# A change to a kernel

A Trainium2 kernel in raw Bass for eight cores. Each change is traced through the code before it is run; then its result is given, and at the end why.

## The inputs

From the reference program:

~~~python
D_MODEL = 1024
BATCH = 1
SEQ = 2048
DEPTH = 1
CONV_WIDTH = D_MODEL
CONV_K = 3
MLA_HEADS = 8
QK_NOPE = 128
QK_ROPE = 64
V_HEAD = 128
Q_LORA = 384
KV_LORA = 256
MLA_WIDTH = MLA_HEADS * V_HEAD
ROPE_THETA = 10000.0
Q_BLOCK = 128
EPS = 1e-6
_SEGMENTS = [CONV_WIDTH, CONV_WIDTH, CONV_WIDTH, CONV_WIDTH,
             Q_LORA, KV_LORA, QK_ROPE, MLA_WIDTH,
             D_MODEL, D_MODEL]
N_IN = int(sum(_SEGMENTS))
SPLIT_POINTS = [int(v) for v in np.cumsum(_SEGMENTS)[:-1]]
kernel_name = "hybrid_conv_mla_gated_merge"
_drawn_inputs = setup_inputs
def setup_inputs(seed: int = 0) -> dict:
    key = jax.random.key(seed)
    ks = jax.random.split(key, 20)
    f32 = jnp.float32
    def w(k, shape, fan_in):
        return jax.random.normal(k, shape, f32) * (fan_in ** -0.5)
    def gain(k, shape):
        return 1.0 + 0.01 * jax.random.normal(k, shape, f32)
    x = jax.random.normal(ks[0], (BATCH, SEQ, D_MODEL), f32)
    c = jax.random.normal(ks[1], (BATCH, D_MODEL), f32)
    positions = jnp.broadcast_to(jnp.arange(SEQ, dtype=jnp.int32)[None, :], (BATCH, SEQ))
    return {
        "x": x,
        "c": c,
        "positions": positions,
        "w_ada": w(ks[2], (DEPTH, D_MODEL, 3 * D_MODEL), D_MODEL) * 0.1,
        "b_ada": 0.01 * jax.random.normal(ks[3], (DEPTH, 3 * D_MODEL), f32),
        "g_pre": gain(ks[4], (DEPTH, D_MODEL)),
        "w_in": w(ks[5], (DEPTH, D_MODEL, N_IN), D_MODEL),
        "conv_w": w(ks[6], (DEPTH, CONV_K, CONV_WIDTH), CONV_K),
        "w_conv_out": w(ks[7], (DEPTH, CONV_WIDTH, D_MODEL), CONV_WIDTH),
        "g_q": gain(ks[8], (DEPTH, Q_LORA)),
        "w_uq": w(ks[9], (DEPTH, Q_LORA, MLA_HEADS * (QK_NOPE + QK_ROPE)), Q_LORA),
        "g_kv": gain(ks[10], (DEPTH, KV_LORA)),
        "w_ukv": w(ks[11], (DEPTH, KV_LORA, MLA_HEADS * (QK_NOPE + V_HEAD)), KV_LORA),
        "w_mla_out": w(ks[12], (DEPTH, MLA_WIDTH, D_MODEL), MLA_WIDTH),
        "w_out": w(ks[13], (DEPTH, D_MODEL, D_MODEL), D_MODEL),
        "g_post": gain(ks[14], (DEPTH, D_MODEL)),
    }
def setup_inputs(seed=0):
    import zlib
    import numpy as np
    out = dict(_drawn_inputs(seed))
    spreads = {}
    factors = {'b_ada': 5.474,
     'g_pre': 8.0,
     'g_q': 22.993,
     'w_uq': 6.15,
     'g_kv': 24.445,
     'w_ukv': 3.416,
     'w_mla_out': 3.444,
     'g_post': 64.0}
    for name, (base, spread) in spreads.items():
        noise = np.random.default_rng([zlib.crc32(name.encode()), seed]).standard_normal(out[name].shape)
        drawn = base * np.exp(spread * noise) if base else spread * noise
        out[name] = __import__('jax').numpy.asarray(drawn.astype(out[name].dtype))
    for name, factor in factors.items():
        out[name] = (out[name] * factor).astype(out[name].dtype)
    return out
~~~

## The kernel

This version passes the check below. Parts that the changes do not touch are left out, as marked.

~~~python
from contextlib import ExitStack
import numpy as np
import concourse.bass as bass
from concourse import mybir
CORES = 8
P = 128
SEQ, D = 2048, 1024
KD = D // P
SB = SEQ // P
RUN = P // CORES
OWN = SB * RUN
TB = OWN // P
CONV_K = 3
# ... lines 14 to 20 stand in the diff
KQ, KL = Q_LORA // P, KV_LORA // P
KVW = KV_LORA + ROPE
EPS = 1e-6
ROPE_THETA = 10000.0
SCALE = float((NOPE + ROPE) ** -0.5)
MASKED = -3.0e38
CH = 512
# ... lines 28 to 33 left out
AX = mybir.AxisListType
C_BADA = 0
C_GPRE = C_BADA + 3 * KD
# ... lines 37 to 40 left out
N_CST = C_ROW + 1
ROUND = 12582912.0
def _parts(x, bits, n):
    out = []
    for _ in range(n - 1):
# ... lines 46 to 48 left out
        out.append(float(p))
# ... lines 50 to 52 left out
TURN_STEPS = 2 + 2 * len(TWO_PI)
TAB_STEPS = 2 + 2 * TURN_STEPS + 1
# ... lines 55 to 79 stand in the diff
    if tile is not None and tile not in W_TILES:
        W_TILES.append(tile)
        TILES.append(tile)
    UNITS.append((kind, i, W_TILES.index(tile) if tile is not None else None))
def _plan():
    w1 = 0
    for j in range(KQ):
# ... lines 87 to 89 left out
        for kind in "vcbz":
# ... lines 91 to 97 left out
    for kind in ("ga", "ya", "zz", "gb"):
# ... lines 99 to 130 left out
    half = HEADS // 2
# ... lines 132 to 144 left out
TILE_AT = {t: s for s, t in enumerate(TILES)}
W_AT = {t: j for j, t in enumerate(W_TILES)}
LAST_USE = {}
for _n, (_, _, _j) in enumerate(UNITS):
    if _j is not None:
        LAST_USE[_j] = _n
# ... lines 151 to 155 left out
def tile_width(t):
    kind = t[0]
    if kind in ("uq", "qr"):
        return 2 * Q_LORA
    return 1024
# ... lines 161 to 200 left out
def attention_steps():
    steps = [("scores", -1, i) for i in range(len(CHUNKS[0]))]
    late = []
    for u in range(len(A_UNITS)):
        n_s = len(CHUNKS[u + 1]) if u + 1 < len(A_UNITS) else 0
        done = late
# ... lines 207 to 224 left out
for _s, _n in TURNS.items():
    if _s[0] == "turn":
        P_LAST[_s[1]] = max(P_LAST.get(_s[1], 0), _n)
def build(nc, xo, xtok, pos, cst, crow, gkv, invf, hmask, wada, xall, xt, w1, kvw, uq, qr, uk, uv, mo, wo, out):
    with ExitStack() as ctx:
        sem = lambda name: ctx.enter_context(nc.semaphore(name))
        sems = lambda name, n: [sem(f"{name}{i}") for i in range(n)]
        psum = ctx.enter_context(nc.psum_tensor("psum", [P, 8, CH], F32))
        base = (nc.sbuf_base + 63) // 64 * 64
        def at(name, kib, shape, dt=F32):
            return nc.alloc_sbuf_tensor_at(name, [P] + list(shape), dt, offset=base + int(kib * 1024))
        ones = at("ones", 0, [P])
        ident = at("ident", 0.5, [P])
        ident_b = at("ident_b", 1, [P], BF16)
        mask_b = at("mask_b", 1.25, [P], BF16)
        consts = at("consts", 1.5, [N_CST])
        ada = at("ada", 1.8125, [3 * KD])
        a_col = at("a_col", 1.90625, [KD])
        g_col = at("g_col", 1.9375, [KD])
        scale_b = at("scale_b", 2.78125, [KD])
# ... lines 245 to 251 left out
        half_mask = at("half_mask", 2.65625, [HALO])
        cos_t = at("cos_t", 2.8125, [TABLE, HALF])
        sin_t = at("sin_t", 5.0625, [TABLE, HALF])
        gkv_row = at("gkv_row", 7.3125, [KV_LORA])
# ... lines 256 to 263 left out
        R = 13.5625
        raw = at("raw", R, [RAW, 1024])
        R += 16
# ... lines 267 to 273 stand in the diff
        pt_hi = at("pt_hi", R + 16, [3, CH], F32R)
        pt_lo = at("pt_lo", R + 22, [3, CH], F32R)
        gate_b2 = at("gate_b2", R + 8, [KD, OWN])
        x_own = at("x_own", R, [TB, D])
        o_fin = at("o_fin", R + 16, [TB, D])
        R += 28
        qn_hi = at("qn_hi", R, [KQ, OWN], F32R)
        qn_lo = at("qn_lo", R + 3, [KQ, OWN], F32R)
        r_q = at("r_q", R + 6, [2, OWN])
# ... lines 283 to 291 stand in the diff
        qd_lo = at("qd_lo", R + 8, [HEADS, OWN], F32R)
        o_lat = at("o_lat", R, [KL, HEADS, SB, RUN])
# ... lines 294 to 296 left out
        pos_i = at("pos_i", R, [TABLE], I32)
        pos_f = at("pos_f", R + 0.125, [TABLE])
        inv_f = at("inv_f", R + 0.25, [HALF])
        ang = at("ang", R + 1, [TABLE, HALF])
        turns = at("turns", R + 3.5, [TABLE, HALF])
        part = at("part", R + 6, [TABLE, HALF])
        s_half = at("s_half", R + 8.5, [TABLE, HALF])
        iota_f = at("iota_f", R + 11, [P])
        lat = at("lat", R + 20, [8, KVW])
        v_t = at("v_t", R + 20, [2, EXT])
        u_t = at("u_t", R + 22.25, [2, SB, RUN + PAD])
# ... lines 308 to 326 stand in the diff
        R += 6
# ... lines 328 to 351 stand in the diff
        kT_lo = at("kT_lo", R + 16, [KL, SEQ], F32R)
        kn_hi = at("kn_hi", R + 32, [SB, KV_LORA], F32R)
        kn_lo = at("kn_lo", R + 48, [SB, KV_LORA], F32R)
# ... lines 355 to 365 left out
        sq_o = at("sq_o", R, [2, CH])
        m_a_d = nc.dram_tensor("m_a_d", (P, KD, OWN), F32)
        zgate_d = nc.dram_tensor("zgate_d", (P, KD, OWN), F32)
# ... lines 369 to 375 stand in the diff
        ma_out = sem("ma_out")
        zg_out = sem("zg_out")
# ... lines 378 to 386 left out
        sq_ready = sem("sq_ready")
        sqs_ready = sem("sqs_ready")
        ss_ready = sem("ss_ready")
        ro_step = sem("ro_step")
        ro_root = sem("ro_root")
        ada_done = sem("ada_done")
# ... lines 393 to 404 stand in the diff
        stat_done = sem("stat_done")
        st_step = sem("st_step")
        st_root = sem("st_root")
        whi = sem("whi")
        wlo = sem("wlo")
# ... lines 410 to 413 left out
        p_full = sem("p_full")
        p_free = sems("p_free", 8)
        u_act = sem("u_act")
# ... lines 417 to 447 left out
        f_free = sems("f_free", 8)
# ... lines 449 to 460 left out
        def bank(n):
            return psum[:, n % 8, :]
        def wait_free(eng, n):
            eng.wait_ge(p_free[n % 8], n // 8 + 1)
        def free(ins, n):
            ins.then_inc(p_free[n % 8], 1)
# ... lines 467 to 476 stand in the diff
        def w_buffer_free(eng, j):
            f = j - W_FINAL - RING_F
# ... lines 479 to 486 stand in the diff
                eng.wait_ge(f_full, (f + 1) * HEADS // 2)
            elif f < 2 + KD:
                eng.wait_ge(f_full, HEADS + f - 1)
            else:
                eng.wait_ge(wo_used, f - 2 - KD + 1)
        def tile_in(eng, t):
# ... lines 493 to 499 stand in the diff
            for m in range(n, -1, -1):
# ... lines 501 to 507 stand in the diff
            if kind in ("v", "z", "zz", "kt", "q", "qrt", "qt"):
                ACT_UNITS[n] = len(ACT_UNITS) + 1
        @blk.sync
# ... lines 511 to 540 stand in the diff
                else:
                    load(TILE_AT[t])
            sp.dma_start(half_mask[:], hmask.to_broadcast([P, HALO])).then_inc(pos_in, 16)
            sp.dma_start(pos_i[:], pos).then_inc(pos_in, 16)
            sp.dma_start(inv_f[:], invf.to_broadcast([P, HALF])).then_inc(pos_in, 16)
            sp.dma_start(gkv_row[:], gkv.to_broadcast([P, KV_LORA])).then_inc(pos_in, 16)
            for s, t in enumerate(TILES):
                if s < START:
# ... lines 549 to 556 stand in the diff
                    for j in range(KD):
                        wait_free(sp, unit("ya", j))
                        wait_free(sp, unit("zz", j))
                    sp.dma_start(m_a_d.ap(), m_a[:]).then_inc(ma_out, 16)
                    sp.dma_start(zgate_d.ap(), zgate[:]).then_inc(zg_out, 16)
                if t == ("xt", 4):
                    for j in range(KD):
                        wait_free(sp, unit("gb", j))
                    sp.dma_start(gate_b_d.ap(), gate_b[:]).then_inc(gb_out, 16)
                if t == ("mo", 0):
                    sp.wait_ge(p_full, unit("q", HEADS - 1) + 1)
                    sp.wait_ge(zg_out, 16)
                    sp.dma_start(zgate2[:], zgate_d.ap()).then_inc(zg_in, 16)
                if t == ("mo", 1):
                    sp.wait_ge(s_full, len(CHUNK_N))
                    sp.wait_ge(ma_out, 16)
                    sp.dma_start(m_a2[:], m_a_d.ap()).then_inc(ma_in, 16)
                    sp.wait_ge(t_full, P_LAST[len(A_UNITS) - 2] + 1)
                    sp.wait_ge(gb_out, 16)
# ... lines 576 to 584 left out
        def subtract(eng, out_, x, hi):
            return eng.tensor_tensor(out_, x, hi.bitcast(F32), ALU.subtract)
        def latents(heads, late):
            blocks = slice(OL_EARLY, SB) if late else slice(0, OL_EARLY)
            cols = slice(blocks.start * RUN, blocks.stop * RUN)
            return (o_lat[:, :, heads, blocks].rearrange("p a h b r -> p a h (b r)"),
                    ol_hi[:, :, heads, cols], ol_lo[:, :, heads, cols])
        def latents_low(eng, heads, part, signal):
            x, hi, lo = latents(heads, part == HEADS // 2)
# ... lines 594 to 598 left out
        def _(pool):
# ... lines 600 to 632 left out
            def key_turn(g):
# ... lines 634 to 637 left out
                if g == 0:
                    pool.wait_ge(tab_sin, 4)
                    pool.wait_ge(qn_lo_r, KQ)
# ... lines 641 to 649 left out
                if g >= 2:
                    pool.wait_ge(p_full, unit("kt", (g - 2, KL)) + 1)
                for d in range(2):
                    pool.tensor_tensor(k_rope[:, g % 2, :, d * ROPE:d * ROPE + HALF], rt_k[:, 0], rt_k[:, 1], ALU.subtract)
# ... lines 654 to 671 stand in the diff
                    angles(n - 2)
                for g, step in EXTRA.get(n, []):
                    if step == 0:
                        key_turn(g)
        @blk.scalar
# ... lines 677 to 685 stand in the diff
                    x = tile_in(act, t)
                    if i >= 1:
                        act.wait_ge(stat_done, i)
                    act.activation(junk_a[:], x, ACT.Square, accum_out=x_ss[:, i:i + 1]).then_inc(stat_done, 1)
                elif t in W_AT:
                    j = W_AT[t]
# ... lines 692 to 726 stand in the diff
                act.activation(y_hi[:, i, :], y_t[:, i % 2, :], ACT.Copy).then_inc(yhi_r, 1)
            def key_extra(g, s):
                if s == 1:
                    act.wait_ge(lt_step, 5 * g + 1)
                    act.activation(kv_t[:, 1, 4 * g:4 * g + 4], kv_t[:, 0, 4 * g:4 * g + 4], ACT.Sqrt).then_inc(lt_root, 1)
                if s == 2:
# ... lines 733 to 739 stand in the diff
                    place += 1
                if kind == "qlat":
                    act.wait_ge(p_full, n + 1)
                    act.activation(q_lat[:, i, :], bank(n)[:, 0:OWN], ACT.Copy)
                    free(act.activation(q_sq[:, i, :], bank(n)[:, 0:OWN], ACT.Square), n)
                elif kind == "v":
# ... lines 746 to 748 left out
                    act.wait_ge(p_full, n + 1)
                    if i >= 2:
                        wait_free(act, unit("c", i - 2))
                    act.activation(v_t[:, i % 2, 0:OWN], bank(n)[:, 0:OWN], ACT.Copy).then_inc(u_act, 1)
                    if i == 3:
                        for k in range(KQ):
                            act.wait_ge(qn_f, k + 1)
                            act.activation(qn_hi[:, k, :], q_lat[:, k, :], ACT.Copy).then_inc(qn_hi_r, 1)
# ... lines 757 to 771 left out
                elif kind in ("ga", "gb"):
# ... lines 773 to 775 left out
                    dst = gate_a if kind == "ga" else gate_b
# ... lines 777 to 780 left out
                elif kind == "kvb":
                    cols, _, width = latent_columns(i)
                    act.wait_ge(p_full, n + 1)
                    free(act.activation(kv_bias[:, cols], bank(n)[:, 0:width], ACT.Copy), n)
                elif kind == "kv":
# ... lines 786 to 791 left out
                    act.activation(junk_l[:], lat[:, i % 8, 0:KV_LORA], ACT.Square,
                                   accum_out=kv_ss[:, i:i + 1]).then_inc(lat_sq, 1)
                elif kind == "kt":
                    g, a = i
                    cols = slice(g * CH, (g + 1) * CH)
                    dst = kT_hi[:, a, cols] if a < KL else kr_hi[:, cols]
# ... lines 798 to 804 left out
                elif kind == "qrt":
                    tb, half = i
# ... lines 807 to 828 left out
            def exponentials(u, first, end):
                for b, c, s_bank, off, w in CHUNKS[u][first:end]:
# ... lines 831 to 834 left out
                    act.activation(probs[:, u % 2, off:off + w], psum[:, s_bank, 0:w], ACT.Exp,
                                   bias=neg_max[:, b:b + 1], scale=SCALE,
                                   accum_out=row_sum[:, b, c:c + 1]).then_inc(s_free[s_bank], 1)
            exponentials(0, 0, len(CHUNKS[0]))
            for what, u, i in STEPS:
                if what == "turn":
# ... lines 841 to 848 left out
                    if u == len(A_UNITS) - 1:
# ... lines 850 to 852 left out
                        for pair in OL_PAIRS[i]:
                            x, hi, _ = latents(two_heads(pair), False)
# ... lines 855 to 870 left out
            x, hi, _ = latents(slice(0, HEADS), True)
# ... lines 872 to 885 left out
            for tb in range(TB):
                for f in range(2):
# ... lines 888 to 891 left out
                    act.activation(sq_o[:, f, :], psum[:, q, :], ACT.Square, accum_out=o_ss[:, tb, f:f + 1]).then_inc(o_sq_r, 1)
# ... lines 893 to 895 left out
        def _(dve):
            def newton(r, root, mean, step, done):
                dve.reciprocal(r, root).then_inc(step, 1)
                dve.wait_ge(step, done + 1)
                dve.scalar_tensor_tensor(out=root, in0=r, scalar=-0.5, in1=r, op0=ALU.mult, op1=ALU.mult).then_inc(step, 1)
                dve.wait_ge(step, done + 2)
                dve.tensor_tensor(root, root, mean, ALU.mult).then_inc(step, 1)
                dve.wait_ge(step, done + 3)
                dve.scalar_tensor_tensor(out=r, in0=root, scalar=1.5, in1=r, op0=ALU.add, op1=ALU.mult).then_inc(step, 1)
                dve.wait_ge(step, done + 4)
# ... lines 906 to 982 stand in the diff
                subtract(dve, y_lo[:, i, :], y_t[:, i % 2, :], y_hi[:, i, :]).then_inc(ylo_r, 1)
            def key_extra(g, s):
                blocks = slice(4 * g, 4 * g + 4)
                four = slice(4 * (g % 2), 4 * (g % 2) + 4)
                if s == 0:
                    dve.wait_ge(lat_sq, 4 * g + 4)
                    dve.tensor_scalar(kv_t[:, 0, blocks], kv_ss[:, blocks], 1.0 / KV_LORA, EPS, ALU.mult, ALU.add).then_inc(lt_step, 1)
                if s == 1:
                    dve.wait_ge(lt_root, g + 1)
                    newton(kv_t[:, 2, blocks], kv_t[:, 1, blocks], kv_t[:, 0, blocks], lt_step, 5 * g + 1)
                    for b in range(4):
                        x = lat[:, 4 * (g % 2) + b, 0:KV_LORA]
                        dve.scalar_tensor_tensor(out=x, in0=x, scalar=kv_t[:, 2, 4 * g + b:4 * g + b + 1],
                                                 in1=gkv_row[:], op0=ALU.mult, op1=ALU.mult).then_inc(lat_n, 1)
                if s == (3 if g < SB // 4 - 2 else 2):
# ... lines 998 to 1004 stand in the diff
                    place += 1
                x = bank(n)[:, 0:OWN]
                if kind == "v":
                    if i == 6:
                        for k in range(KD):
                            ins = dve.tensor_scalar(b_bc[:, k, :], ones[:], ada[:, k:k + 1], None, ALU.mult)
                        ins.then_inc(bb_ready, 1)
                    if i == 2:
                        dve.wait_ge(qs_root, 1)
                        newton(q_sq[:, 0, :], r_q[:, 1, :], r_q[:, 0, :], qs_step, 1)
                        for k in range(KQ):
                            dve.scalar_tensor_tensor(out=q_lat[:, k, :], in0=q_lat[:, k, :],
                                                     scalar=consts[:, C_GQ + k:C_GQ + k + 1], in1=q_sq[:, 0, :],
                                                     op0=ALU.mult, op1=ALU.mult).then_inc(qn_f, 1)
                    if i == 4:
                        for k in range(KQ):
                            dve.wait_ge(qn_hi_r, k + 1)
                            subtract(dve, qn_lo[:, k, :], q_lat[:, k, :], qn_hi[:, k, :]).then_inc(qn_lo_r, 1)
                    if i >= 2:
                        wait_free(dve, unit("c", i - 2))
                    dve.wait_ge(u_act, ACT_UNITS[n])
                    free(dve.tensor_tensor(v_t[:, i % 2, OWN:EXT], bank(n)[:, OWN:EXT], half_mask[:], ALU.mult), n)
                elif kind == "c":
                    dve.wait_ge(p_full, n + 1)
                    wait_free(dve, unit("v", i))
                    if i >= 1:
# ... lines 1031 to 1037 left out
                    for tap in range(CONV_K):
# ... lines 1039 to 1042 left out
                        else:
                            dve.wait_ge(cv_step, 3 * i + tap)
                            dve.scalar_tensor_tensor(out=cv, in0=u, scalar=w_tap, in1=cv, op0=ALU.mult,
                                                     op1=ALU.add).then_inc(cv_step, 1)
# ... lines 1047 to 1088 left out
                elif kind == "kvb":
                    _, part_i, width = latent_columns(i)
                    dve.wait_ge(p_full, n + 1)
                    for k in range(KD):
                        cols = kw_raw[:, part_i][:, k * width:(k + 1) * width]
# ... lines 1094 to 1250 left out
            for tb in range(TB):
                st = lambda n: o_t[:, tb, n:n + 1]
                def gained(f):
                    half = slice(f * CH, (f + 1) * CH)
# ... lines 1255 to 1257 left out
                dve.tensor_scalar(st(0), o_ss[:, tb, 0:1], 1.0 / D, EPS, ALU.mult, ALU.add).then_inc(o_step, 1)
# ... lines 1259 to 1261 left out
                dve.scalar_tensor_tensor(out=st(0), in0=o_ss[:, tb, 1:2], scalar=1.0 / D, in1=st(0), op0=ALU.mult,
                                         op1=ALU.add).then_inc(o_step, 1)
# ... lines 1264 to 1267 left out
                for f in range(2):
                    half = slice(f * CH, (f + 1) * CH)
                    dve.scalar_tensor_tensor(out=o_fin[:, tb, half], in0=o_fin[:, tb, half], scalar=st(2),
                                             in1=x_own[:, tb, half], op0=ALU.mult, op1=ALU.add).then_inc(o_done, 1)
        @blk.tensor
        def _(pe):
            def passes(out_, a, b, start, stop):
                pe.matmul(out_, a[0], b[1], start=start, stop=False)
# ... lines 1276 to 1308 stand in the diff
                if n >= 8:
                    wait_free(pe, n - 8)
                if j is not None:
                    split_ready(j)
                    w = w_split(j)
                o = bank(n)
                if kind in ("v", "c", "b", "z", "ga", "zz", "gb"):
                    width = EXT if kind in "vc" else OWN
# ... lines 1317 to 1328 left out
                elif kind == "gg":
                    pe.wait_ge(diag_ready, 3)
                    for k in range(4):
                        ins = pe.matmul(o[:, k * P:(k + 1) * P], ones[:], diag[:, 4 * i + k, :], start=True, stop=True,
                                        skip_group_check=True)
                elif kind == "kvb":
                    _, part_i, width = latent_columns(i)
# ... lines 1336 to 1367 left out
                elif kind == "qrt":
                    tb, half = i
# ... lines 1370 to 1505 left out
        "w1": _np.concatenate([tiles(w_in[:, lat0:kv0]), conv, gates[1], tiles(w_co), gates[0], gates[2]]),
# ... lines 1507 to 1517 left out
    for core in range(CORES):
        own = (_np.arange(SB)[:, None] * P + core * RUN + _np.arange(RUN)).reshape(-1)
        halo = (_np.arange(SB)[:, None] * P + core * RUN - PAD + _np.arange(PAD)).reshape(-1)
        at = _np.concatenate([own, _np.maximum(halo, 0)])
# ... lines 1522 to 1541 left out
~~~

## The check

Each version is built for the chip and then run in the instruction-level simulator with its race detector on. The run must end, and the outputs must be finite and agree with the reference within bounds. A version can fail by a data race, a semaphore race, a deadlock, NaN or inf, wrong values, a read of memory that it has not written, or a refusal by the build. The simulator fills memory that was never written with NaN and refuses most reads of bytes that still belong to an earlier tile.

## Change 1, to the kernel above

~~~diff
--- before.py
+++ after.py
@@ -14,7 +14,6 @@
 PAD = CONV_K - 1
 HALO = SB * PAD
 EXT = OWN + HALO
-EXT_AT = [*range(0, EXT - P, P), EXT - P]
 HEADS, NOPE, ROPE, VD = 8, 128, 64, 128
 HALF = ROPE // 2
 Q_LORA, KV_LORA = 384, 256
@@ -55,25 +54,27 @@
 TABLE = SB + TB
 RAW = 4
 RING, RING_F = 3, 5
-RING_START = 6
-START = RING + RING_START
 AHEAD = 2
 UNITS = []
 TILES = []
-FIRST = KQ + 4
-H_GROUPS = [(0, 2), (2, 3), (3, 4), (4, 5), (5, 6), (6, 7), (7, 8)]
-H_POOL = 7
-BY_POOL = (2, 4)
-START_LOW = {3: 0, 6: 1, 7: 2, 10: 3, 11: 4, 12: 5, 14: 6}
-START_ROOT = 1
-R_AT = 128
-ADA_RAW = 7
-START_LOADS = [("ada", 0), ("ada", 1), ("ada", 2), ("ada", 3), ("w1", 0), ("ada", 4), ("ada", 5), ("w1", 1), ("ada", 6),
-               ("ada", 7), ("w1", 2), ("ada", 8), ("ada", 9), ("w1", 3), ("ada", 10), ("ada", 11), ("w1", 4), ("w1", 5),
-               ("ada", 12), ("ada", 13), ("w1", 6), ("ada", 14), ("ada", 15), ("w1", 7), ("w1", 8)]
-START_PRODUCTS = [(n, k) for n in range(3) for k in range(4)] + [(n, 4) for n in range(3)] + [(3, k) for k in range(5)] \
-    + [(n, 5) for n in range(4)] + [(4, k) for k in range(6)] + [(5, k) for k in range(6)] + [(n, 6) for n in range(6)] \
-    + [(6, k) for k in range(7)] + [(n, 7) for n in range(FIRST)]
+FIRST = 8
+START = FIRST + RING
+ADA_RAW = 8
+START_LOADS = [("ada", 0), ("ada", 1), ("w1", 0), ("w1", 1), ("ada", 2), ("ada", 3), ("w1", 2), ("ada", 4), ("ada", 5),
+               ("w1", 3), ("ada", 6), ("ada", 7), ("w1", 4), ("ada", 8), ("ada", 9), ("w1", 5), ("ada", 10), ("ada", 11),
+               ("w1", 6), ("ada", 12), ("ada", 13), ("w1", 7), ("ada", 14), ("ada", 15), ("w1", 8), ("w1", 9), ("w1", 10)]
+def start_products():
+    lag = 2
+    when = {}
+    for n in range(FIRST):
+        for k in range(KD):
+            when[n, k] = max(START_LOADS.index(("w1", n)), START_LOADS.index(("ada", 2 * k + 1)) + lag, 6 + k)
+    return sorted(when, key=lambda p: (when[p], p[1], p[0]))
+START_PRODUCTS = start_products()
+START_FIRST, START_LAST = {}, {}
+for _n, _k in START_PRODUCTS:
+    START_FIRST.setdefault(_n, _k)
+    START_LAST[_n] = _k
 EXTRA = {}
 W_TILES = []
 def _unit(kind, i, tile=None):
@@ -267,7 +268,6 @@
         w_hi = at("w_hi", R, [RING, 1024], F32R)
         w_lo = at("w_lo", R + 12, [RING, 1024], F32R)
         q_lat = at("q_lat", R + 24, [KQ, OWN])
-        start_hi, start_lo = [], []
         junk_l = at("junk_l", R + 27, [KV_LORA])
         rt_k = at("rt_k", R + 24, [4, 4, HALF])
         probs = at("probs", R, [2, SEQ])
@@ -283,9 +283,7 @@
         q_rope1 = at("q_rope1", R + 6, [4, P])
         zgate2 = at("zgate2", R, [KD, OWN])
         R += 8
-        for n in range(2):
-            start_hi.append(at(f"start_hi{n}", R + 8 * n, [1024], F32R))
-            start_lo.append(at(f"start_lo{n}", R + 8 * n + 4, [1024], F32R))
+        direct = [at(f"direct{n}", R + 4 * n, [1024]) for n in range(4)]
         zgate = at("zgate", R, [KD, OWN])
         m_a = at("m_a", R + 8, [KD, OWN])
         qd_hi = at("qd_hi", R, [HEADS, OWN], F32R)
@@ -308,19 +306,16 @@
         cv_t = at("cv_t", R + 24.5, [2, OWN])
         sg_t = at("sg_t", R + 26.5, [2, OWN])
         y_t = at("y_t", R + 28.5, [2, OWN])
-        r_o = at("r_o", R + 22.25, [3, len(EXT_AT)])
-        r_diag = at("r_diag", R + 22.5, [len(EXT_AT), P])
+        r_o = at("r_o", R + 22.25, [3, EXT])
         q_rope0 = at("q_rope0", R + 30, [4, P])
         gate_b = at("gate_b", R + 32, [KD, OWN])
-        start_hi.append(at("start_hi2", R + 32, [1024], F32R))
-        start_lo.append(at("start_lo2", R + 36, [1024], F32R))
+        direct += [at(f"direct{n}", R + 32 + 4 * (n - 4), [1024]) for n in (4, 5)]
         qt_hi = at("qt_hi", R, [KL, SB, HEADS, RUN], F32R)
         qt_lo = at("qt_lo", R + 16, [KL, SB, HEADS, RUN], F32R)
         qr_s = at("qr_s", R + 32, [SB, HEADS, RUN], F32R)
         f_hi = at("f_hi", R, [RING_F, 1024], F32R)
         f_lo = at("f_lo", R + 20, [RING_F, 1024], F32R)
         R += 40
-        junk = at("junk", R, [1024])
         k_rope = at("k_rope", R, [2, 4, P])
         rt = at("rt", R + 4, [4, 4, HALF])
         o_n = at("o_n", R, [4, KV_LORA])
@@ -328,24 +323,18 @@
         q_rope = q_rope0, q_rope1
         h_f = at("h_f", R, [KD, EXT])
         squares = at("squares", R + 9, [KD, EXT])
-        sq_sum = at("sq_sum", R + 18, [2, EXT])
+        c_in = at("c_in", R + 27, [D])
         kw_raw = at("kw_raw", R, [KD * KVW])
         diag = at("diag", R + 76, [KD, P])
         junk_a = at("junk_a", R + 68, [1024])
-        product = at("product", R + 72, [1024])
         q_sq = at("q_sq", R + 13, [KQ, OWN])
         h_hi = at("h_hi", R + 18, [KD, EXT], F32R)
         h_lo = at("h_lo", R + 27, [KD, EXT], F32R)
         y_hi = at("y_hi", R + 36, [KD, OWN], F32R)
         y_lo = at("y_lo", R + 44, [KD, OWN], F32R)
-        ada_raw = [at(f"ada_raw{n}", R + kib, [D]) for n, kib in enumerate((36, 40, 44, 48, 60, 68, 76))]
+        ada_raw = [at(f"ada_raw{n}", R + kib, [D]) for n, kib in enumerate((36, 40, 44, 48, 60, 68, 72, 76))]
         gate_a = at("gate_a", R + 52, [KD, OWN])
-        start_hi.append(at("start_hi3", R + 52, [1024], F32R))
-        start_lo.append(at("start_lo3", R + 56, [1024], F32R))
-        start_hi.append(at("start_hi4", R + 9, [1024], F32R))
-        start_lo.append(at("start_lo4", R + 72, [1024], F32R))
-        start_hi.append(at("start_hi5", R + 60, [1024], F32R))
-        start_lo.append(at("start_lo5", R + 76, [1024], F32R))
+        direct += [at(f"direct{n}", R + 52 + 4 * (n - 6), [1024]) for n in (6, 7)]
         b_bc = at("b_bc", R + 60, [KD, P])
         c_row = at("c_row", R + 64, [D])
         kT_hi = at("kT_hi", R, [KL, SEQ], F32R)
@@ -369,7 +358,8 @@
         gate_b_d = nc.dram_tensor("gate_b_d", (P, KD, OWN), F32)
         cst_in = sem("cst_in")
         crow_in = sem("crow_in")
-        xo_in = sem("xo_in")
+        xo_in = sems("xo_in", 2)
+        direct_in = sems("direct_in", FIRST)
         pos_in = sem("pos_in")
         raw_in = sems("raw_in", RAW)
         ada_in = sems("ada_in", ADA_RAW)
@@ -393,12 +383,11 @@
         col_step = sem("col_step")
         gate_done = sem("gate_done")
         hhi_ready = sem("hhi_ready")
-        hlo_p = sem("hlo_p")
-        hlo_d = sem("hlo_d")
-        rb_ready = sem("rb_ready")
+        hlo_ready = sem("hlo_ready")
+        c_full = sem("c_full")
+        c_ready = sem("c_ready")
+        hf_ready = sem("hf_ready")
         xr_ready = sem("xr_ready")
-        prod_ready = sem("prod_ready")
-        ada_act = sem("ada_act")
         kw_in = sem("kw_in")
         bb_ready = sem("bb_ready")
         diag_ready = sem("diag_ready")
@@ -467,10 +456,8 @@
         def unit(*key):
             return UNIT_AT[key]
         def w_split(j):
-            if RING <= j < START:
-                return start_hi[j - RING], start_lo[j - RING]
             if j < W_FINAL:
-                slot = j if j < RING else (j - RING_START) % RING
+                slot = (j - FIRST) % RING
                 return w_hi[:, slot, :], w_lo[:, slot, :]
             f = j - W_FINAL
             return f_hi[:, f % RING_F, :], f_lo[:, f % RING_F, :]
@@ -479,8 +466,7 @@
             if j < START:
                 return
             if j < W_FINAL:
-                before = j - RING if j >= START + RING else j - START
-                eng.wait_ge(p_full, LAST_USE[before] + 1)
+                eng.wait_ge(p_full, LAST_USE[j - RING] + 1)
             elif f < 0:
                 eng.wait_ge(s_full, len(CHUNK_N))
             elif f < 2:
@@ -493,7 +479,7 @@
             if t[0] == "ada":
                 eng.wait_ge(ada_in[t[1] % ADA_RAW], 16 * (t[1] // ADA_RAW + 1))
                 return ada_raw[t[1] % ADA_RAW][:]
-            s = TILE_AT[t]
+            s = TILE_AT[t] - FIRST
             eng.wait_ge(raw_in[s % RAW], 16 * (s // RAW + 1))
             return raw[:, s % RAW, 0:tile_width(t)]
         def stop_at(n):
@@ -501,7 +487,7 @@
                 if UNITS[m][2] is not None:
                     j = min(UNITS[m][2] + AHEAD, W_FINAL - 1)
                     if n < FIRST:
-                        j = START + min(n, 1)
+                        j = START - 2 + (n >= KQ)
                     return TILE_AT[W_TILES[j]]
         ACT_UNITS = {}
         for n, (kind, i, _) in enumerate(UNITS):
@@ -511,30 +497,31 @@
         def _(sp):
             def load_ada(i):
                 if i >= ADA_RAW:
-                    before = i - ADA_RAW
-                    by_pool = sum(m <= before for m in BY_POOL)
-                    if before in BY_POOL:
-                        sp.wait_ge(prod_ready, by_pool)
-                    else:
-                        sp.wait_ge(ada_done, before + 1 - by_pool)
+                    sp.wait_ge(ada_done, i - ADA_RAW + 1)
                 sp.dma_start(ada_raw[i % ADA_RAW][:], wada[i]).then_inc(ada_in[i % ADA_RAW], 16)
             source = {"gate": wada, "stat": xall, "w1": w1, "xt": xt, "uq": uq, "qr": qr,
                       "uk": uk, "uv": uv, "mo": mo, "wo": wo}
             def load(s):
                 kind, i = t = TILES[s]
-                if s >= RAW:
+                if s < FIRST:
+                    sp.dma_start(direct[s][:], w1[i]).then_inc(direct_in[s], 16)
+                    return
+                if s >= FIRST + RAW:
                     before = TILES[s - RAW]
                     if before[0] == "gate":
                         sp.wait_ge(gate_done, before[1] + 1)
                     elif before[0] == "stat":
                         sp.wait_ge(stat_done, before[1] + 1)
                     else:
-                        sp.wait_ge(wlo, W_AT[before] + 1)
+                        sp.wait_ge(wlo, W_AT[before] - FIRST + 1)
                 n = {"gate": 2 * KD + i}.get(kind, i)
-                sp.dma_start(raw[:, s % RAW, 0:tile_width(t)], source[kind][n]).then_inc(raw_in[s % RAW], 16)
+                place = (s - FIRST) % RAW
+                sp.dma_start(raw[:, place, 0:tile_width(t)], source[kind][n]).then_inc(raw_in[place], 16)
+            sp.dma_start(c_in[0:1, :], crow).then_inc(crow_in, 16)
+            for half in range(2):
+                rows = slice(half * KD // 2, (half + 1) * KD // 2)
+                sp.dma_start(h_f[:, rows, :], xo[:, rows, :]).then_inc(xo_in[half], 16)
             sp.dma_start(consts[:], cst).then_inc(cst_in, 16)
-            sp.dma_start(h_f[:], xo).then_inc(xo_in, 16)
-            sp.dma_start(c_row[:], crow.to_broadcast([P, D])).then_inc(crow_in, 16)
             for t in START_LOADS:
                 if t[0] == "ada":
                     load_ada(t[1])
@@ -549,8 +536,8 @@
                     continue
                 load(s)
                 if t in KW_BEHIND:
-                    sp.wait_ge(hlo_p, H_POOL)
-                    sp.wait_ge(hlo_d, KD - H_POOL)
+                    sp.wait_ge(hlo_ready, KD)
+                    sp.wait_ge(p_full, FIRST)
                     _, part_i, _ = latent_columns(KW_BEHIND.index(t))
                     sp.dma_start(kw_raw[:, part_i], kvw[:, part_i]).then_inc(kw_in, 16)
                 if t == LAST_GATE:
@@ -654,18 +641,10 @@
                     ins = pool.tensor_tensor(k_rope[:, g % 2, :, d * ROPE + HALF:(d + 1) * ROPE], rt_k[:, 2], rt_k[:, 3],
                                              ALU.add)
                 ins.then_inc(key_turned, 1)
-            def product_of(m):
-                x = tile_in(pool, ("ada", BY_POOL[m]))
-                if m >= 1:
-                    pool.wait_ge(ada_act, m)
-                pool.tensor_tensor(product[:], x, c_row[:], ALU.mult).then_inc(prod_ready, 1)
             def h_low(k):
                 pool.wait_ge(hhi_ready, k + 1)
-                subtract(pool, h_lo[:, k, :], h_f[:, k, :], h_hi[:, k, :]).then_inc(hlo_p, 1)
-            pool.wait_ge(crow_in, 16)
-            product_of(0)
-            product_of(1)
-            for k in range(H_POOL):
+                subtract(pool, h_lo[:, k, :], h_f[:, k, :], h_hi[:, k, :]).then_inc(hlo_ready, 1)
+            for k in range(KD):
                 h_low(k)
             for n, (kind, i, _) in enumerate(UNITS):
                 if 2 <= n < 2 + TAB_STEPS:
@@ -677,9 +656,12 @@
         def _(act):
             act.wait_ge(ready, 1)
             act.activation(o_t[:, 0, 3:4], ones[:, 0:1], ACT.Sqrt)
-            act.wait_ge(xo_in, 16)
-            for half in (slice(0, KD // 2), slice(KD // 2, KD)):
-                act.activation(squares[:, half, :], h_f[:, half, :], ACT.Square).then_inc(sq_ready, 1)
+            act.wait_ge(c_full, 1)
+            act.activation(c_row[:].rearrange("p (f n) -> p f n", f=2), psum[:, 5:7, :], ACT.Copy).then_inc(c_ready, 1)
+            for half in range(2):
+                rows = slice(half * KD // 2, (half + 1) * KD // 2)
+                act.wait_ge(xo_in[half], 16)
+                act.activation(squares[:, rows, :], h_f[:, rows, :], ACT.Square).then_inc(sq_ready, 1)
             def prepare(t):
                 kind, i = t
                 if kind == "stat":
@@ -692,35 +674,16 @@
                     x = tile_in(act, t)
                     w_buffer_free(act, j)
                     act.activation(w_split(j)[0][:, 0:tile_width(t)], x, ACT.Copy).then_inc(whi, 1)
-            def product_sum(m):
-                act.wait_ge(prod_ready, m + 1)
-                column = BY_POOL[m] // 2 + KD * (BY_POOL[m] % 2)
-                act.activation(product[:], product[:], ACT.Copy, accum_out=ada[:, column:column + 1]).then_inc(ada_act, 1)
-            def h_block(k):
-                g = [g for g, (first, end) in enumerate(H_GROUPS) if first <= k < end][0]
-                act.wait_ge(col_step, 2 * g + 3)
-                act.wait_ge(xr_ready, 1 + k // (KD // 2))
-                for dst in (h_hi, h_f):
-                    ins = act.activation(dst[:, k, :], h_f[:, k, :], ACT.Identity, bias=ada[:, k:k + 1],
-                                         scale=a_col[:, k:k + 1])
-                ins.then_inc(hhi_ready, 1)
             act.wait_ge(ro_step, 1)
             act.activation(r_o[:, 1, :], r_o[:, 0, :], ACT.Sqrt).then_inc(ro_root, 1)
-            product_sum(0)
-            prepare(W_TILES[0])
-            h_block(0)
-            product_sum(1)
-            h_block(1)
-            prepare(W_TILES[1])
-            h_block(2)
-            prepare(W_TILES[2])
-            h_block(3)
-            for k in range(4, KD):
-                prepare(W_TILES[k - 1])
-                if k == KD - 1:
-                    prepare(W_TILES[FIRST])
-                h_block(k)
-            for j in range(FIRST + 1, START):
+            for k in range(KD):
+                act.wait_ge(col_step, 2 * k + 3)
+                act.wait_ge(xr_ready, 1 + k // (KD // 2))
+                act.activation(h_f[:, k, :], h_f[:, k, :], ACT.Identity, bias=ada[:, k:k + 1],
+                               scale=a_col[:, k:k + 1]).then_inc(hf_ready, 1)
+                act.wait_ge(hf_ready, k + 1)
+                act.activation(h_hi[:, k, :], h_f[:, k, :], ACT.Copy).then_inc(hhi_ready, 1)
+            for j in range(FIRST, START - 1):
                 prepare(W_TILES[j])
             def y_high(i):
                 act.wait_ge(y_ready, i + 1)
@@ -733,7 +696,7 @@
                     four = slice(4 * (g % 2), 4 * (g % 2) + 4)
                     act.wait_ge(lat_n, 4 * g + 4)
                     act.activation(kn_hi[:, 4 * g:4 * g + 4, :], lat[:, four, 0:KV_LORA], ACT.Copy).then_inc(kn_hi_r, 1)
-            place = START
+            place = START - 1
             for n, (kind, i, _) in enumerate(UNITS):
                 while place <= stop_at(n - 1 if n == unit("kv", SB - 1) else n):
                     prepare(TILES[place])
@@ -906,77 +869,57 @@
             dve.wait_ge(ready, 6)
             dve.wait_ge(cst_in, 16)
             dve.tensor_scalar(mask_b[:], iota_f[:], consts[:, C_ROW:C_ROW + 1], MASKED, ALU.is_gt, ALU.mult).then_inc(ready, 1)
-            def modulation(t, column, done):
+            def modulation(t, column):
                 x = tile_in(dve, t)
-                if done >= 1:
-                    dve.wait_ge(ada_done if t[0] == "ada" else gate_done, done)
-                dve.scalar_tensor_tensor(out=junk[:], in0=x, scalar=1.0, in1=c_row[:], op0=ALU.mult, op1=ALU.mult,
+                dve.scalar_tensor_tensor(out=x, in0=x, scalar=1.0, in1=c_row[:], op0=ALU.mult, op1=ALU.mult,
                                          accum_out=ada[:, column:column + 1])\
                    .then_inc(ada_done if t[0] == "ada" else gate_done, 1)
             def prepare(t):
                 kind, i = t
                 if kind == "gate":
-                    modulation(t, 2 * KD + i, i)
+                    modulation(t, 2 * KD + i)
                 elif t in W_AT:
                     j = W_AT[t]
                     cols = slice(0, tile_width(t))
                     hi, lo = w_split(j)
-                    dve.wait_ge(whi, j + 1)
-                    subtract(dve, lo[:, cols], raw[:, TILE_AT[t] % RAW, cols], hi[:, cols]).then_inc(wlo, 1)
+                    dve.wait_ge(whi, j - FIRST + 1)
+                    subtract(dve, lo[:, cols], raw[:, (TILE_AT[t] - FIRST) % RAW, cols], hi[:, cols]).then_inc(wlo, 1)
             dve.tensor_scalar(scale_b[:], consts[:, C_BADA + KD:C_BADA + 2 * KD], 1.0, None, ALU.add).then_inc(col_step, 1)
             dve.wait_ge(col_step, 1)
-            summed = [0]
             for half in range(2):
+                rows = squares[:, half * KD // 2:(half + 1) * KD // 2, :]
                 dve.wait_ge(sq_ready, half + 1)
-                dve.tensor_reduce(sq_sum[:, half, :],
-                                  squares[:, half * KD // 2:(half + 1) * KD // 2, :].rearrange("p k n -> p n k"),
-                                  AX.X, ALU.add).then_inc(sqs_ready, 1)
-            dve.wait_ge(sqs_ready, 2)
-            dve.tensor_tensor(sq_sum[:, 0, :], sq_sum[:, 0, :], sq_sum[:, 1, :], ALU.add).then_inc(sqs_ready, 1)
-            def h_columns(g):
-                first, end = H_GROUPS[g]
-                last = 2 * end - 1
-                dve.wait_ge(ada_done, last + 1 - sum(i <= last for i in BY_POOL))
-                if sum(i <= last for i in BY_POOL):
-                    dve.wait_ge(ada_act, sum(i <= last for i in BY_POOL))
-                m = slice(first, end)
-                dve.tensor_tensor(ada[:, m], ada[:, m], consts[:, C_BADA + first:C_BADA + end], ALU.add)
-                dve.tensor_tensor(a_col[:, m], ada[:, KD + first:KD + end], scale_b[:, m], ALU.add).then_inc(col_step, 1)
-                dve.wait_ge(col_step, 2 * g + 2)
-                dve.tensor_tensor(a_col[:, m], a_col[:, m], consts[:, C_GPRE + first:C_GPRE + end], ALU.mult).then_inc(col_step, 1)
+                dve.tensor_tensor(rows[:, 0:2, :], rows[:, 0:2, :], rows[:, 2:4, :], ALU.add).then_inc(sqs_ready, 1)
+                dve.wait_ge(sqs_ready, 2 * half + 1)
+                dve.tensor_tensor(rows[:, 0, :], rows[:, 0, :], rows[:, 1, :], ALU.add).then_inc(sqs_ready, 1)
+            dve.wait_ge(sqs_ready, 4)
+            dve.tensor_tensor(squares[:, 0, :], squares[:, 0, :], squares[:, KD // 2, :], ALU.add).then_inc(sqs_ready, 1)
+            def h_columns(k):
+                dve.wait_ge(ada_done, 2 * k + 2)
+                m = slice(k, k + 1)
+                dve.tensor_tensor(ada[:, m], ada[:, m], consts[:, C_BADA + k:C_BADA + k + 1], ALU.add)
+                dve.tensor_tensor(a_col[:, m], ada[:, KD + k:KD + k + 1], scale_b[:, m], ALU.add).then_inc(col_step, 1)
+                dve.wait_ge(col_step, 2 * k + 2)
+                dve.tensor_tensor(a_col[:, m], a_col[:, m], consts[:, C_GPRE + k:C_GPRE + k + 1], ALU.mult).then_inc(col_step, 1)
             def normed(half):
-                dve.wait_ge(rb_ready, 1)
                 rows = slice(half * KD // 2, (half + 1) * KD // 2)
                 dve.tensor_tensor(h_f[:, rows, :], h_f[:, rows, :],
-                                  psum[:, 7, R_AT:R_AT + EXT].unsqueeze(1).to_broadcast([P, KD // 2, EXT]),
-                                  ALU.mult).then_inc(xr_ready, 1)
-            def h_low(m):
-                dve.wait_ge(hhi_ready, m + 1)
-                subtract(dve, h_lo[:, m, :], h_f[:, m, :], h_hi[:, m, :]).then_inc(hlo_d, 1)
-            dve.wait_ge(crow_in, 16)
+                                  r_o[:, 2, :].unsqueeze(1).to_broadcast([P, KD // 2, EXT]), ALU.mult).then_inc(xr_ready, 1)
+            dve.wait_ge(c_ready, 1)
             for i in range(2 * KD):
-                if i not in BY_POOL:
-                    modulation(("ada", i), i // 2 + KD * (i % 2), summed[0])
-                    summed[0] += 1
+                modulation(("ada", i), i // 2 + KD * (i % 2))
                 if i == 0:
                     dve.wait_ge(ss_ready, 1)
-                    dve.tensor_scalar(r_o[:, 0, :], psum[:, 7, 0:len(EXT_AT)], 1.0 / D, EPS, ALU.mult, ALU.add).then_inc(ro_step, 1)
+                    dve.tensor_scalar(r_o[:, 0, :], psum[:, 7, 0:EXT], 1.0 / D, EPS, ALU.mult, ALU.add).then_inc(ro_step, 1)
+                if i == 1:
                     dve.wait_ge(ro_root, 1)
                     newton(r_o[:, 2, :], r_o[:, 1, :], r_o[:, 0, :], ro_step, 1)
-                    for b in range(len(EXT_AT)):
-                        ins = dve.tensor_scalar(r_diag[:, b, :], ident[:], r_o[:, 2, b:b + 1], None, ALU.mult)
-                    ins.then_inc(ro_step, 1)
-                if i == START_ROOT:
                     normed(0)
-                for g in range(len(H_GROUPS)):
-                    if i == 2 * H_GROUPS[g][1] - (2 if 2 * H_GROUPS[g][1] - 1 in BY_POOL else 1):
-                        h_columns(g)
-                if i == KD - 1:
+                if i % 2:
+                    h_columns(i // 2)
+                if i == 5:
                     normed(1)
-                if i in START_LOW:
-                    prepare(W_TILES[START_LOW[i]])
-            h_low(KD - 1)
-            for j in range(FIRST, START):
+            for j in range(FIRST, START - 1):
                 prepare(W_TILES[j])
             def y_low(i):
                 dve.wait_ge(yhi_r, i + 1)
@@ -998,7 +941,7 @@
                     dve.wait_ge(kn_hi_r, g + 1)
                     subtract(dve, kn_lo[:, 4 * g:4 * g + 4, :], lat[:, four, 0:KV_LORA],
                              kn_hi[:, 4 * g:4 * g + 4, :]).then_inc(kn_lo_r, 1)
-            place = START
+            place = START - 1
             for n, (kind, i, _) in enumerate(UNITS):
                 while place <= stop_at(n - 1 if n == unit("kv", SB - 1) else n):
                     prepare(TILES[place])
@@ -1276,33 +1219,27 @@
                 pe.matmul(out_, a[1], b[0], start=False, stop=False)
                 return pe.matmul(out_, a[0], b[0], start=False, stop=stop)
             pe.wait_ge(ready, 6)
-            pe.wait_ge(sqs_ready, 3)
-            for b, first in enumerate(EXT_AT):
-                ins = pe.matmul(psum[:, 7, b:b + 1], sq_sum[:, 0, first:first + P], ones[:, 0:1], start=True, stop=True,
-                                skip_group_check=True)
-            ins.then_inc(ss_ready, 1)
-            pe.wait_ge(ro_step, 6)
-            for b, first in enumerate(EXT_AT):
-                new = EXT_AT[b - 1] + P - first if b else 0
-                ins = pe.matmul(psum[:, 7, R_AT + first + new:R_AT + first + P], ones[:], r_diag[:, b, new:], start=True,
-                                stop=True, skip_group_check=True)
-            ins.then_inc(rb_ready, 1)
+            pe.wait_ge(crow_in, 16)
+            for f in range(2):
+                ins = pe.matmul(psum[:, 5 + f, :], ones[0:1, :], c_in[0:1, f * CH:(f + 1) * CH], start=True, stop=True)
+            ins.then_inc(c_full, 1)
+            pe.wait_ge(sqs_ready, 5)
+            pe.matmul(psum[:, 7, 0:EXT], ones[:], squares[:, 0, :], start=True, stop=True).then_inc(ss_ready, 1)
             def split_ready(j):
-                pe.wait_ge(wlo, j + 1)
+                pe.wait_ge(wlo, j - FIRST + 1)
             def columns(pair, k, n=P):
                 return tuple(x[:, k * n:(k + 1) * n] for x in pair)
+            pe.wait_ge(ro_step, 1)
             for n, k in START_PRODUCTS:
-                if k == 0:
-                    split_ready(n)
-                if k < H_POOL:
-                    pe.wait_ge(hlo_p, k + 1)
-                else:
-                    pe.wait_ge(hlo_d, k - H_POOL + 1)
+                if k == START_FIRST[n]:
+                    pe.wait_ge(direct_in[n], 16)
+                pe.wait_ge(hf_ready, k + 1)
                 width = EXT if UNITS[n][0] in "vc" else OWN
-                ins = passes(bank(n)[:, 0:width], columns(w_split(n), k), (h_hi[:, k, 0:width], h_lo[:, k, 0:width]),
-                             k == 0, k == KD - 1)
-                if k == KD - 1:
+                ins = pe.matmul(bank(n)[:, 0:width], direct[n][:, k * P:(k + 1) * P], h_f[:, k, 0:width],
+                                start=k == START_FIRST[n], stop=k == START_LAST[n])
+                if k == START_LAST[n]:
                     ins.then_inc(p_full, 1)
+            pe.wait_ge(hlo_ready, KD)
             for n, (kind, i, j) in enumerate(UNITS):
                 if n < FIRST:
                     continue
~~~

### Trace

1. The diff in order.
- `EXT_AT` goes. `FIRST` 7→8, `START` 9→11, `ADA_RAW` 7→8, and there is a new load list and computed product order.
- `start_hi`/`start_lo` become `direct[0..7]`. `r_o` widens to [3, 288]. `junk`, `product`, `sq_sum` and `r_diag` go; `c_in` is new.
- `xo_in` becomes two semaphores. New: `direct_in`, `hlo_ready`, `c_full`, `c_ready`, `hf_ready`.
- Split slots, raw slots and `whi`/`wlo` counts shift by `FIRST`.
- SP, Pool, ACT, DVE and PE start-up is rewritten. `c` is broadcast through banks 5 and 6, and square sums go through bank 7. Products of units 0..7 use unsplit fp32 operands.

2. Space. EXT = 256 + 32 = 288. `r_o` takes 3456 bytes, R+22.25 to R+25.625, across later `u_t` and `cv_t`. `direct0..3` take R..R+16, the extent of the old `start_hi0`..`start_lo1`. `direct4,5` take R+32..40, under `gate_b`, and `direct6,7` take R+52..60, under `gate_a`. In the last region `h_f` is 0..9, `squares` 9..18, `h_hi` 18..27, `c_in` 27..31 (under `h_lo`), and `ada_raw` is at 36, 40, 44, 48, 60, 68, 72, 76. `c_row` is at 64..68. No two tensors live together at the start overlap, apart from `c_in`/`h_lo`, taken below.

3. Broadcast of c. SP fills `c_in[0:1, :]` and PE waits `crow_in` 16. Two matmuls of `ones[0:1, :]` write banks 5 and 6, 512 fp32 each, one bank per instruction. Only the second increments `c_full`; the Trainium skill's TensorE page has matmuls complete in order, so one increment covers both. ACT waits `c_full` 1, copies `psum[:, 5:7, :]` to `c_row` and raises `c_ready`; DVE waits `c_ready` before modulation 0. Only partition 0 of `c_in` is written, and only it is read. `h_lo` overwrites `c_in` from Pool after `hhi_ready`, behind `c_full` on ACT.

4. Square sums. ACT squares each half after its `xo_in[half]`. DVE half 0: pairs added, count 1, wait 1, count 2. Half 1: count 3, wait 3, count 4. Then wait 4, and the last add gives 5, which PE awaits. The ones matmul leaves the total on every partition of `psum[:, 7, 0:EXT]`, width 288 ≤ 512. DVE reads it after `ss_ready` and sets `ro_step` 1; ACT roots; `newton` with done = 1 waits 2, 3, 4, 5. So `r_o[:, 2, :]` is complete before `normed(0)`.

5. Could products overwrite banks 5, 6 or 7 early? Before any product, PE has `pe.wait_ge(ro_step, 1)`, raised by the DVE read of bank 7. Each product has `pe.wait_ge(hf_ready, k + 1)`. `hf_ready` 1 needs `col_step` 3, hence modulations 0 and 1, hence `c_ready`. ACT's read of banks 5 and 6 is therefore finished.

6. Modulation. `ada_raw` has 8 slots. `load_ada(8)` waits `ada_done` 1, which modulation 0 raises after its in-place write; `load_ada(15)` waits 8. `ada_in` reaches 16, then 32. For k = 0, `h_columns` waits `ada_done` 2, raises `col_step` to 2, waits 2, raises 3; ACT waits 3. For k = 7 the counts are 16, 16, and ACT waits 17. The starting 1 comes from `scale_b`. Columns `i // 2 + KD * (i % 2)` give shift k and scale k.

7. h on ACT. Rows 0..3 need `xr_ready` 1 (i = 1), rows 4..7 need 2 (i = 5). The waited ACT squares precede both normalisations through `sqs_ready` and `ss_ready`. `h_f` is rewritten in place, `hf_ready` is waited by ACT itself, then `h_hi` is copied. Pool waits `hhi_ready` k+1. PE reads `h_f` meanwhile, but nobody writes it. The later writer is the `kw_raw` DMA, gated by `hlo_ready` 8 and `p_full` 8, covering Pool's and PE's reads.

8. Product order. `when` never falls in k for a fixed n: for n = 0 it starts at max(2, 3, 6) = 6. Hence first k is 0 and last is 7 for every n. For k = 7, `ada 15` is at index 23, so `when` is 25 for all n, and ties go by n. `p_full` thus counts 1..8 in unit order. Each unit has its own bank, so a start flag clears no other group's bits. Unit 7 is the newly included one; its ACT consumer still waits `p_full` n+1.

9. Start-up deadlock? SP waits only on `ada_done` within `START_LOADS`; modulations need `crow_in` and `xo_in`, issued first. `load(8..10)` meets no wait, since the test is `s >= 12`. PE waits `direct_in[n]` at k = 0, and every transfer is issued without waiting on PE products. No cycle.

10. Rings. Raw: tile 8 uses place 0, count 16; 11 uses place 3; 12 reuses 0 after `wlo` ≥ 1 if tile 8 is a weight. Split: j = 8, 9, 10 fill slots 0, 1, 2; j = 11 reuses slot 0 after `LAST_USE[8] + 1`. `wlo` for j is j − 7 in producer order, matching `split_ready`. ACT and DVE prepare 8 and 9, then start at place 10. `stop_at(0)` gives tile 9, so nothing; n = 3 gives 10. At n = 9, if its tile is 9, tile 11 waits for unit 8, which PE can finish with tile 8 and the earlier frees.

11. This needs `TILES[0..10]` to be `w1` 0..10. The passing code shows the first nine are; whether a `stat` or `gate` tile precedes `w1` 10 lies in left-out plan lines. Such a tile would be skipped by `if s < START`. That remains a risk, not a finding.

12. Later owners. `u_t` and `cv_t` over `r_o`, `gate_a`/`gate_b`/`zgate` over `direct`, `junk_a` over `ada_raw[5]`, and `b_bc` over `ada_raw[4]` are all written after start products or modulations, through `p_full`, `col_step` or `ada_done`. Gate modulation now writes `raw` in place; SP reloads only after `gate_done`. The PE waits of `hlo_p`/`hlo_d` are replaced by `pe.wait_ge(hlo_ready, KD)` before unit 8.

13. Removed names (`junk`, `product`, `EXT_AT`, `hlo_p`) have no remaining use in printed lines. fp32 matmul operands match in dtype on both sides, and fp32 keeps at least the split's accuracy.

14. Weighing: no fault is found in printed lines. The riskiest new access is the products' reuse of banks 5..7, closed by `ro_step` and `hf_ready`. The remaining doubt is the hidden tile order. The forecast is a pass.

Verdict before the run: it passes the check (chance of passing: 77 in 100).

### Result

The version failed with a data race.

~~~text
RaceCondition: Single-core race (core 0)
READ(half_mask_65) without proper synchronization with prior op WRITE(half_mask_65) that updates pos_in to 16, but this READ only waited on pos_in >= 0. The prior op is SDMA packets on HWDGE queue of SP (qSPDynamicHW) engines 0,1,2,3,4,5,6,7,8,9,10,11,12,13,14,15 (#31 on engine 0).
Prior Instruction I-214 :  SP DMACopy out=[dt.float32@half_mask_65_set:[[32, 128], [1, 32]]] in=[dt.float32@in_hmask_set:[[0, 128], [1, 32]]] queue=qSPDynamicHW mode=Copy oob_is_err=True cce_op=AluOpType.bypass single_packet=False ant_dge_precooked=True  update:S[pos_in]+=16
Current Instruction I-1790 : DVE TensorTensor wait:S[u_act]>=1 out=[dt.float32@v_t_114_set+256:[[576, 128], [1, 32]]] in=[dt.float32@psum_set+1792:[[4096, 128], [1, 32]], dt.float32@half_mask_65_set:[[32, 128], [1, 32]]] op=AluOpType.mult  update:S[p_free3]++1
~~~

## Trying a fix

The message sets the DVE `TensorTensor` that reads `half_mask` against SP's `half_mask` DMA. PSUM offset 1792 is 3 * 512 + 256, so the reader is unit 3, the first `v`; `u_act` >= 1 orders it after ACT, which waits for no `pos_in`, and DVE has waited for no `pos_in`. Before the change, `START` was 9 and DVE prepared tiles 9 and 10 before that read. SP loaded both after `half_mask`, so their completions covered it. Now `START_LOADS` carries `w1` 8, 9 and 10, all issued before `half_mask`, and `stop_at(3)` ends at tile 10. That incidental order is gone. DVE needs a wait of its own. Four DMAs share `pos_in`, 16 each, so only 64 proves that this one landed; it also covers DVE's later `gkv_row` reads.

~~~diff
--- before.py
+++ after.py
@@ -967,4 +967,6 @@
                         wait_free(dve, unit("c", i - 2))
                     dve.wait_ge(u_act, ACT_UNITS[n])
+                    if i == 0:
+                        dve.wait_ge(pos_in, 64)
                     free(dve.tensor_tensor(v_t[:, i % 2, OWN:EXT], bank(n)[:, OWN:EXT], half_mask[:], ALU.mult), n)
                 elif kind == "c":
~~~

The count 64 is the sum of the four printed increments, so the wait covers the mask DMA in full. SP issues those DMAs after `START_LOADS`, whose last wait, `ada_done` 8, DVE has met before any unit; no cycle arises. A left-out increment of `pos_in` could spoil the count, and another access that leaned on the old load order may still show. Neither is visible in printed lines, so a pass is the likelier outcome. Chance of passing: 82 in 100.

The patched version passed the check.

The run confirms that the wait removes the reported race and that the count of 64 is reached; the patched version was not run on a chip. The patch cures the fault and keeps the whole change. The first `v` multiply now also waits for `pos_i`, `inv_f` and `gkv_row`. A semaphore of its own for `half_mask` would avoid that.

## Why change 1 failed

The Trainium skill's DMA page says that a completion increment lands after every earlier write from its SDMA engine. So a later 16-engine load, reached through `whi` and ACT's wait on `raw_in`, had shown the mask landed before the change. A load issued ahead of the mask shows nothing.

On a chip nothing orders the read either, so stale mask bytes are possible; how often is not run.

The trace in hindsight. Step 10 held the evidence and passed over it: "`stop_at(0)` gives tile 9, so nothing; n = 3 gives 10." The count is right, but it was used only for the rings. Nobody asked what the earlier preparation of tiles 9 and 10 at units 0 and 1 had been ordering. No step visited `half_mask` or `pos_in`, although `half_mask[:], ALU.mult` stands printed in the `v` branch with only `u_act` directly before it.

Setting SP's issue order beside `place = START - 1` would have exposed the missing wait.

Step 12 checked overlaid buffers, the gate tiles' in-place write and PE's new wait, but not the mask, so step 14's forecast of a pass was wrong. Its forecast doubt, the hidden tile order, is not what the run met, and the patched version passed. The recounted numbers of steps 2, 4, 6 and 8 hold.

To carry over. When a change moves which loads are issued or prepared before a point, list every DMA whose reader has no wait of its own and find the later load on the same queue whose completion had covered it. If that load is now issued ahead of the DMA, or is no longer waited for before the read, and nothing else that the reader has waited for covers the DMA, give the reader a wait of its own.
